# A change to a kernel

A Trainium2 kernel in raw Bass for eight cores. Each change is traced through the code before it is run; then its result is given, and at the end why.

## The inputs

From the reference program:

~~~python
D_MODEL = 1024
BATCH = 8
SEQ = 4096
DEPTH = 2
D_MIX = D_MODEL
D_A = D_MIX // 2
D_B = D_MIX - D_A
CHUNK = 128
H_A = 4
HD_A = D_A // H_A
H_B = 4
HD_B = D_B // H_B
CONV_W = 31
D_FF = 4 * D_MODEL
IN_COLS = 2 * D_A + 2 * D_B
EPS = 1e-6
def setup_inputs(seed: int = 0) -> dict:
    key = jax.random.key(seed)
    ks = jax.random.split(key, 20)
    f32 = jnp.float32
    nrm = lambda k, shape, scale: jax.random.normal(k, shape, f32) * scale
    return {
        "x": jax.random.normal(ks[0], (BATCH, SEQ, D_MODEL), f32),
        "norm1_g": 1.0 + nrm(ks[1], (DEPTH, D_MODEL), 0.05),
        "w_in": nrm(ks[2], (DEPTH, D_MODEL, IN_COLS), D_MODEL ** -0.5),
        "sgu_ln_g": 1.0 + nrm(ks[3], (DEPTH, D_A), 0.05),
        "sgu_ln_b": nrm(ks[4], (DEPTH, D_A), 0.02),
        "sgu_w": nrm(ks[5], (DEPTH, H_A, CHUNK, CHUNK), CHUNK ** -0.5),
        "sgu_b": 1.0 + nrm(ks[6], (DEPTH, H_A, CHUNK), 0.1),
        "conv_w": nrm(ks[7], (DEPTH, CONV_W, D_B), CONV_W ** -0.5),
        "conv_b": nrm(ks[8], (DEPTH, D_B), 0.02),
        "conv_ln_g": 1.0 + nrm(ks[9], (DEPTH, D_B), 0.05),
        "conv_ln_b": nrm(ks[10], (DEPTH, D_B), 0.02),
        "w_out": nrm(ks[11], (DEPTH, D_MIX, D_MODEL), D_MIX ** -0.5),
        "norm2_g": 1.0 + nrm(ks[12], (DEPTH, D_MODEL), 0.05),
        "w_ff1": nrm(ks[13], (DEPTH, D_MODEL, D_FF), D_MODEL ** -0.5),
        "w_ff2": nrm(ks[14], (DEPTH, D_FF, D_MODEL), D_FF ** -0.5),
        "final_g": 1.0 + nrm(ks[15], (D_MODEL,), 0.05),
    }
~~~

## The kernel

This version passes the check below. Parts that the changes do not touch are left out, as marked.

~~~python
import numpy as np
from contextlib import ExitStack
import concourse.bass as bass
import concourse.mybir as mybir
from concourse.bass_utils import run_bass_kernel_spmd
F32 = mybir.dt.float32
BF16 = mybir.dt.bfloat16
AF = mybir.ActivationFunctionType
ALU = mybir.AluOpType
AX = mybir.AxisListType
D = 1024
T = 4096
# ... lines 13 to 22 left out
PH = 8
CH = 16
GA = 128 // CH
# ... lines 26 to 29 left out
O_G1, O_G2, O_GF, O_SLG, O_SLB, O_CB, O_CG, O_CBE = 0, 16, 32, 40, 48, 56, 120, 184
NPV = 248
T_WS, T_BIAS = 0, 1024
NPT = 2048
# ... lines 34 to 42 left out
    def up(self, name, *key, by=1):
        self.count[name] = self.count.get(name, 0) + by
        self.noted[(name,) + key] = self.count[name]
        return self.sem(name), by
    def at(self, name, *key):
        v = self.noted[(name,) + key] if self.strict else self.noted.get((name,) + key, 1)
        return self.sem(name), v
# ... lines 50 to 52 left out
    def wait_ge(self, sem, value):
        if self.seen.get(sem.name, 0) < value:
            self.e.wait_ge(sem, value)
            self.seen[sem.name] = value
def build_pass(noted, place, strict):
# ... lines 58 to 64 left out
    pt_d = nc.dram_tensor("pt", [128, NPT], F32, kind="ExternalInput").ap()
# ... lines 66 to 73 left out
    sb = lambda name, shape, dt: st.enter_context(nc.sbuf_tensor(name, shape, dt))
    XR = sb("X", [128, 3, 8, 512], F32)
    H = sb("H", [128, 8, TP], BF16)
    U = sb("U", [128, 4, TP], BF16)
    VF = sb("VF", [128, 16, 512], BF16)
    GPC = sb("GP", [128, 4, GA, HALO + NM], BF16)
    W = sb("W", [128, NSLOT, 8, 512], BF16)
    RT = sb("RT", [128, 4, 512], F32)
    NSD = sb("NSD", [128, 2, 512], F32)
    SQN = sb("SQN", [128, 8, 512], BF16)
    TAIL = sb("TAIL", [128, 2, 4, GA, HALO], BF16)
    PV = sb("PV", [128, NPV], F32)
    TAPS = sb("TAPS", [128, 64, NS], BF16)
    MASK = sb("MASK", [128, CH], BF16)
# ... lines 88 to 90 left out
    ONESJ = sb("ONESJ", [128, 128], BF16)
    NEGJ = sb("NEGJ", [128, 128], BF16)
    CBS = sb("CBS", [128, 8], F32)
# ... lines 94 to 101 left out
    up, at = ev.up, ev.at
# ... lines 103 to 105 left out
    pvc = lambda off, i: PV[:, off + i: off + i + 1]
# ... lines 107 to 110 left out
    NJF = VF_f32[:, NPT:NPT + 128]
    WMN = VF[:].rearrange("p a b -> p (a b)")[:, 2 * NPT + 256:2 * NPT + 256 + 1024]
    RTB = RT[:].rearrange("p a b -> p (a b)").bitcast(BF16)
# ... lines 114 to 117 left out
    chunked = lambda ap: ap.rearrange("p (n j c) -> p n j c", j=PH, n=4)
# ... lines 119 to 125 left out
    xflat16 = lambda k: xflat(k).bitcast(BF16)
    taps_of = lambda s, gi: xflat16(tslot(s, gi))[:, 0:5120]
    csq_of = lambda s, gi: xflat16(tslot(s, gi))[:, 5120:7168]
    cs_of = lambda s, gi: xflat16(tslot(s, gi))[:, 7168:7424]
    mean_of = lambda s, gi: xflat(tslot(s, gi))[:, 3712:3968]
# ... lines 131 to 138 stand in the diff
    r_w1 = lambda t, q, k: (6 if t < 2 else 24) + 4 * q + k
# ... lines 140 to 146 stand in the diff
            return ("ps_wo", s, t, 4 * k + 3)
        q, k = divmod(k - 2, 4)
        return ("ps_ff1", s, q, t, 4 * k + 3) if k < 2 else ("ps_ff2", s, q, t, 4 * (k - 2) + 3)
    def slot_free(s, r):
        g = NREQ * s + r - NSLOT
        return slot_left(*divmod(g, NREQ)) if g >= 0 else None
# ... lines 153 to 160 left out
    def norm_in(kind, s, t, dc):
        if kind == "n1":
# ... lines 163 to 167 left out
    carried = lambda s, t: ("n1", s + 1, t) if s % 2 == 0 else ("nf", s, t)
    last_before_v = lambda s: ("nf", s - 1, 3) if s == 2 else ("n1", s, 3)
    def tensor_program():
# ... lines 171 to 173 left out
        turn = {"banks": [0], "i": 0}
        norms = []
        def banks(*bs):
            turn["banks"], turn["i"] = bs, 0
        def take(ps_event, emptied, b=None):
            if b is None:
                b = turn["banks"][turn["i"] % len(turn["banks"])]
# ... lines 181 to 186 left out
        def norm_sum(kind, s, t):
            place["norm_no", kind, s, t] = len(norms)
            place["norm", len(norms)] = (kind, s, t)
            norms.append((kind, s, t))
            b = take(("ps_ss", kind, s, t), ("ln", kind, s, t))
            for dc in range(8):
                pe.wait_ge(*at("sq", kind, s, t, dc))
                ins = mm(bank(b), lhsT=ONESB[:], rhs=SQN[:, dc, :], start=(dc == 0), stop=(dc == 7))
            ins.then_inc(*up("ps_ss", kind, s, t))
        def weight_ready(s, r, quarter=None):
            if s == 0 and r < 2:
                pe.wait_ge(*at("wq%d_%d" % (r, quarter)))
# ... lines 199 to 205 stand in the diff
                    pe.wait_ge(*at("h", "n1", s, t, dc))
                    ins = mm(bank(b), lhsT=W[:, slot(r), dc, gi * 128:(gi + 1) * 128], rhs=H[:, dc, tsl(t)],
                             start=(dc == 0), stop=(dc == 7))
                ins.then_inc(*up(nm, s, t, gi))
        def conv(s, gi):
# ... lines 211 to 215 left out
            for a in range(GA):
# ... lines 217 to 225 left out
        def center(s, gi):
            b = take(("ps_mean", s, gi), ("mean", s, gi))
            pe.wait_ge(*at("cs", s, gi))
            mm(bank(b)[:, 0:NM], lhsT=NEGJ[:], rhs=cs_of(s, gi), start=True, stop=True).then_inc(*up("ps_mean", s, gi))
        def var(s, gi):
            b = take(("ps_var", s, gi), ("cln", s, gi))
            pe.wait_ge(*at("csq", s, gi))
            for a in range(GA):
                ins = mm(bank(b)[:, 0:NM], lhsT=ONESJ[:], rhs=csq_of(s, gi)[:, a * NM:(a + 1) * NM], start=(a == 0), stop=(a == GA - 1))
            ins.then_inc(*up("ps_var", s, gi))
        def v(s, n):
            b = take(("ps_v", s, n), ("gv", s, n))
            weight_ready(s, R_V)
            for dc in range(8):
                pe.wait_ge(*at("h", "n1", s, n // 4, dc))
                ins = mm(bank(b), lhsT=H[:, dc, n * 128:(n + 1) * 128], rhs=W[:, slot(R_V), dc, :], start=(dc == 0), stop=(dc == 7))
            ins.then_inc(*up("ps_v", s, n))
        def u(s, t, h):
            b = take(("ps_u", s, t, h), ("u", s, t, h))
            weight_ready(s, R_U)
            for dc in range(8):
                ins = mm(bank(b), lhsT=W[:, slot(R_U), dc, h * 128:(h + 1) * 128], rhs=H[:, dc, tsl(t)],
                         start=(dc == 0), stop=(dc == 7))
            ins.then_inc(*up("ps_u", s, t, h))
        def sgu(s, h, cg):
            b = take(("ps_sgu", s, h, cg), ("sgb", s, h, cg))
            pe.wait_ge(*at("wm"))
            for i in range(4):
                pe.wait_ge(*at("vn", s, cg * 4 + i))
                ins = mm(bank(b)[:, i * 128:(i + 1) * 128], lhsT=VN[:, cg * 4 + i, h * 128:(h + 1) * 128],
                         rhs=WM[:, (s % 2) * 4 + h, :], start=True, stop=True)
            ins.then_inc(*up("ps_sgu", s, h, cg))
        def wout(s, t, dco, b, kcs, first=True, last=True):
            r = r_wo(t, dco // 4)
            weight_ready(s, r)
            for kc in kcs:
# ... lines 262 to 267 left out
                ins = mm(bank(b), lhsT=W[:, slot(r), kc, (dco % 4) * 128:(dco % 4 + 1) * 128], rhs=rhs,
                         start=(first and kc == kcs[0]), stop=(last and kc == kcs[-1]))
# ... lines 270 to 286 left out
                ins = mm(bank(b), lhsT=W[:, slot(r), hc, (dco % 4) * 128:(dco % 4 + 1) * 128], rhs=Fb[:, t % 2, hc, :],
                         start=(hc == 0), stop=(hc == 7))
            ins.then_inc(*up("ps_ff2", s, q, t, dco))
        banks(0, 1, 2, 3, 4, 5, 6, 7)
# ... lines 291 to 359 stand in the diff
                ta, tb = 2 * blk, 2 * blk + 1
                if blk == 0:
                    held = {}
                    for dco in range(6):
                        held[dco] = take(("ps_wo", s, 0, dco), ("xo", s, 0, dco))
                        wout(s, 0, dco, held[dco], (4, 5, 6), last=False)
                    for dco in range(8):
                        if dco < 6:
                            wout(s, 0, dco, held[dco], (0, 1, 2, 3, 7), first=False)
                        else:
                            wout(s, 0, dco, take(("ps_wo", s, 0, dco), ("xo", s, 0, dco)), (4, 5, 6, 0, 1, 2, 3, 7))
                else:
                    for dco in range(8):
                        wout(s, ta, dco, take(("ps_wo", s, ta, dco), ("xo", s, ta, dco)), range(8))
                        if dco == 1:
                            norm_sum(*carried(s, 1))
                for dco in range(8):
                    wout(s, tb, dco, take(("ps_wo", s, tb, dco), ("xo", s, tb, dco)), range(8))
                    if dco == 1:
                        norm_sum("n2", s, ta)
                for q in range(3):
                    for hc in range(8):
                        ff1(s, q, ta, hc)
                        if q == 0 and hc == 1:
                            norm_sum("n2", s, tb)
# ... lines 385 to 388 left out
                    for dco in range(8):
                        ff2(s, q, tb, dco)
                        if s == 1 and blk == 1 and dco == 0:
                            norm_sum("n1", 2, q)
# ... lines 393 to 396 left out
                for hc in range(8):
                    ff1(s, 3, tb, hc)
                    if hc == 1:
                        norm_sum(*carried(s, ta))
                for dco in range(8):
                    ff2(s, 3, tb, dco)
                    if s == 1 and blk == 1 and dco == 5:
                        norm_sum("n1", 2, 3)
        norm_sum("nf", NSTEP - 1, 3)
    def vector_program():
        dve = Engine(nc.vector)
        vec = nc.vector
        def h_op(kind, s, t, dc):
            dve.wait_ge(*at("rstd", kind, s, t))
            dve.wait_ge(*at(*norm_x(kind, s, t, dc)))
            out, x, ns = H[:, dc, tsl(t)], norm_in(kind, s, t, dc), NSD[:, place["norm_no", kind, s, t] % 2, :]
            if kind == "n2":
                dve.wait_ge(*at("ps_v", s, 4 * t + 3))
                dve.wait_ge(*at("ps_u", s, t, 3))
            elif s > 0:
                dve.wait_ge(*at("ps_ff1", s - 1, 3, t, 7))
            vec.scalar_tensor_tensor(out=out, in0=x, scalar=pvc(O_G1 if kind == "n1" else O_G2, (s % 2) * 8 + dc), in1=ns,
                                     op0=ALU.mult, op1=ALU.mult).then_inc(*up("h", kind, s, t, dc))
        def final_op(s, t, dc):
            dve.wait_ge(*at("rstd", "nf", s, t))
            dve.wait_ge(*at("xf", s, 3, t, dc))
            no = place["norm_no", "nf", s, t]
            x = norm_in("nf", s, t, dc)
            vec.scalar_tensor_tensor(out=x, in0=x, scalar=pvc(O_GF, dc), in1=NSD[:, no % 2, :],
                                     op0=ALU.mult, op1=ALU.mult).then_inc(*up("fin", s, t, dc))
        def carry_op(s, t, dc):
            if s % 2 == 0:
                h_op("n1", s + 1, t, dc)
            else:
                final_op(s, t, dc)
        def glu(s, t, gi):
            dve.wait_ge(*at("sig", s, t, gi))
            dve.wait_ge(*at("ps_val", s, t, gi))
# ... lines 435 to 441 stand in the diff
            out = GPC[:, :, :, 0:HALO]
            if s < 2:
                ins = vec.memset(out, 0.0)
            else:
                dve.wait_ge(*at("tail", s - 2, 3))
                ins = vec.tensor_copy(out=out, in_=TAIL[:, s % 2])
            ins.then_inc(*up("gp_halo", s))
        def reduce(s, gi):
            dve.wait_ge(*at("ps_conv", s, gi))
            if gi >= 2:
                dve.wait_ge(*at("ps_mean", s, gi - 2))
            vec.tensor_reduce(out=cs_of(s, gi), in_=bank(4, 4).rearrange("p (a m) -> p m a", a=GA), op=ALU.add,
                              axis=AX.X).then_inc(*up("cs", s, gi))
            if s < 2:
                dve.wait_ge(*at("gp_in%d" % gi, s))
                vec.tensor_copy(out=TAIL[:, s % 2, gi], in_=GPC[:, gi, :, NM:NM + HALO]).then_inc(*up("tail", s, gi))
        def evac(s, gi):
            dve.wait_ge(*at("mean", s, gi))
            if gi >= 2:
                dve.wait_ge(*at("silu", s, gi - 2))
            elif s % 2 == 1:
                dve.wait_ge(*at("xs2_0", s - 1))
                dve.wait_ge(*at("xs2_1", s - 1))
                dve.wait_ge(*at("h", "n1", s, 2, 7))
            elif s > 0:
                dve.wait_ge(*at("out2_0", s - 1))
                dve.wait_ge(*at("out2_1", s - 1))
            else:
                dve.wait_ge(*at("const", "cbc"))
            for a in range(GA):
                i = ((s % 2) * 4 + gi) * GA + a
                vec.scalar_tensor_tensor(out=cc(gi)[:, a * NM:(a + 1) * NM], in0=bank(4 + a // 2)[:, (a % 2) * NM:(a % 2 + 1) * NM],
                                         scalar=CBC[:, i:i + 1], in1=mean_of(s, gi), op0=ALU.add, op1=ALU.add
                                         ).then_inc(*up("cev", s, gi, a))
        def norm_c(s, gi):
            c3 = cc(gi).rearrange("p (a m) -> p a m", a=GA)
            dve.wait_ge(*at("crs", s, gi))
            dve.wait_ge(*at("csq", s, gi))
            vec.tensor_tensor(out=c3, in0=c3, in1=mean_of(s, gi).unsqueeze(1).to_broadcast([128, GA, NM]), op=ALU.mult
                              ).then_inc(*up("cn", s, gi))
        def v_stat(s, n):
            dve.wait_ge(*at("gv", s, n))
            vec.bn_stats(out=ST[:, n, :], in_=gv(n)).then_inc(*up("st", s, n))
            dve.wait_ge(*at("st", s, n))
            if s > 0:
                dve.wait_ge(*at("sdv", s - 1, n // 4))
            vec.bn_aggr(out=MV[:, n, :], in_=ST[:, n, :]).then_inc(*up("mv", s, n))
        def v_norm(s, n):
            dve.wait_ge(*at("rv", s, n // 4))
            if s > 0:
                dve.wait_ge(*at("ps_ff2", s - 1, 3, 3, 7))
            else:
                dve.wait_ge(*at("const", "add1"))
                dve.wait_ge(*at("wm_out"))
            vec.tensor_scalar(out=VN[:, n, :], in0=gv(n), scalar1=MV[:, n, 0:1], scalar2=RV[:, n:n + 1],
                              op0=ALU.subtract, op1=ALU.mult).then_inc(*up("vn", s, n))
        def sgu(s, h, cg):
            lh = (s % 2) * 4 + h
            dve.wait_ge(*at("ps_sgu", s, h, cg))
            dve.wait_ge(*at("sp_out%d" % h, s))
            vec.scalar_tensor_tensor(
                out=U[:, h, tsl(cg)].rearrange("p (i c) -> p i c", i=4),
                in0=bank(place["ps_sgu", s, h, cg]).rearrange("p (i c) -> p i c", i=4), scalar=pvc(O_SLG, lh),
                in1=ADD[:, lh, :].unsqueeze(1).to_broadcast([128, 4, 128]),
                op0=ALU.mult, op1=ALU.add).then_inc(*up("sgb", s, h, cg))
        def mix(s, t, h):
            dve.wait_ge(*at("u", s, t, h))
            dve.wait_ge(*at("sgb", s, h, t))
            a = U[:, h, tsl(t)]
            vec.tensor_tensor(out=a, in0=a, in1=ug(t, h), op=ALU.mult).then_inc(*up("mix_a", s, t, h))
        def tap_build(s):
            if s == 0:
                dve.wait_ge(*at("h", "n1", 0, 1, 7))
            dve.wait_ge(*at("taps"))
            dve.wait_ge(*at("mask"))
            for k in range(2):
                emit_taps(vec, s, 0, k).then_inc(*up("tap_dve", s, 0, k))
        def wout(s, t, dco):
# ... lines 520 to 522 left out
            vec.tensor_tensor(out=x, in0=bank(place["ps_wo", s, t, dco]), in1=x, op=ALU.add).then_inc(*up("xo", s, t, dco))
        def ff1(s, q, t, hc):
# ... lines 525 to 527 left out
            elif t >= 2:
# ... lines 529 to 531 left out
            vec.tensor_tensor(out=Fb[:, t % 2, hc, :], in0=bank(place["ps_ff1", s, q, t, hc]), in1=RT[:, relu_no(s, q, t, hc) % 4, :],
                              op=ALU.mult).then_inc(*up("f", s, q, t, hc))
        def ff2(s, q, t, dco):
# ... lines 535 to 541 left out
            vec.tensor_tensor(out=x, in0=bank(place["ps_ff2", s, q, t, dco]), in1=x, op=ALU.add).then_inc(*up("xf", s, q, t, dco))
        vec.memset(ONESB[:], 1.0).then_inc(*up("const", "onesb0"))
        vec.memset(EPSC[:], EPS).then_inc(*up("const", "onesb"))
        dve.wait_ge(*at("pv"))
        for dc in range(8):
            h_op("n1", 0, 0, dc)
# ... lines 548 to 581 stand in the diff
                                  in0=PV[:, O_CB:O_CB + 64].rearrange("p (g a) -> p g a", a=GA),
# ... lines 583 to 641 stand in the diff
                ta, tb = 2 * blk, 2 * blk + 1
                for dco in range(8):
                    wout(s, ta, dco)
                    if blk == 1 and dco == 2:
                        for dc in range(8):
                            carry_op(s, 1, dc)
                for dco in range(8):
                    wout(s, tb, dco)
                    if dco == 2:
                        for dc in range(8):
                            h_op("n2", s, ta, dc)
                for q in range(3):
                    for hc in range(8):
                        ff1(s, q, ta, hc)
                        if q == 0 and 2 <= hc < 6:
                            h_op("n2", s, tb, 2 * hc - 4)
                            h_op("n2", s, tb, 2 * hc - 3)
# ... lines 659 to 662 left out
                    for dco in range(8):
                        ff2(s, q, tb, dco)
                        if s == 1 and blk == 1 and q < 2:
                            h_op("n1", 2, q, dco)
                for hc in range(8):
                    ff1(s, 3, ta, hc)
                for dco in range(8):
                    ff2(s, 3, ta, dco)
                    if s == 1 and blk == 1:
                        h_op("n1", 2, 2, dco)
# ... lines 673 to 679 left out
        for dc in range(8):
            final_op(NSTEP - 1, 3, dc)
    def scalar_program():
# ... lines 683 to 692 left out
        def rstd(kind, s, t):
            no = place["norm_no", kind, s, t]
            ns = NSD[:, no % 2, :]
            act.wait_ge(*at("ps_ss", kind, s, t))
            if no > 1:
                act.wait_ge(*at(*norm_left(*place["norm", no - 2])))
            activation(out=ns, in_=bank(place["ps_ss", kind, s, t]), func=AF.Ln, bias=EPSC[:], scale=1.0 / D
                       ).then_inc(*up("ln", kind, s, t))
            act.wait_ge(*at("ln", kind, s, t))
            activation(out=ns, in_=ns, func=AF.Exp, scale=-0.5).then_inc(*up("rstd", kind, s, t))
        def squares(kind, s, t):
# ... lines 704 to 714 stand in the diff
                       ).then_inc(*up("sig", s, t, gi))
        def mean(s, gi):
            act.wait_ge(*at("ps_mean", s, gi))
            if gi >= 2:
                act.wait_ge(*at("cn", s, gi - 2))
            activation(out=mean_of(s, gi), in_=bank(place["ps_mean", s, gi])[:, 0:NM], func=AF.Identity
                       ).then_inc(*up("mean", s, gi))
        def square(s, gi):
            act.wait_ge(*at("cev", s, gi, GA - 1))
            if gi >= 2:
                act.wait_ge(*at("ps_var", s, gi - 2))
            activation(out=csq_of(s, gi), in_=cc(gi), func=AF.Square).then_inc(*up("csq", s, gi))
        def var_ln(s, gi):
            act.wait_ge(*at("ps_var", s, gi))
            activation(out=mean_of(s, gi), in_=bank(place["ps_var", s, gi])[:, 0:NM], func=AF.Ln, bias=EPSC[:], scale=1.0 / 128.0
                       ).then_inc(*up("cln", s, gi))
        def var_exp(s, gi):
            act.wait_ge(*at("cln", s, gi))
            activation(out=mean_of(s, gi), in_=mean_of(s, gi), func=AF.Exp, scale=-0.5).then_inc(*up("crs", s, gi))
# ... lines 734 to 743 left out
        def silu(s, gi):
            act.wait_ge(*at("cn", s, gi))
            act.wait_ge(*at("ps_conv", s, gi))
            if s < 2:
                act.wait_ge(*at("tail", s, gi))
            for a in range(GA):
                i = ((s % 2) * 4 + gi) * GA + a
                activation(out=GPC[:, gi, a, HALO:HALO + NM], in_=cc(gi)[:, a * NM:(a + 1) * NM], func=AF.Silu,
                           bias=pvc(O_CBE, i), scale=pvc(O_CG, i)
                           ).then_inc(*(up("silu", s, gi) if a == GA - 1 else up("silu_a", s, gi, a)))
        def v(s, n):
            act.wait_ge(*at("ps_v", s, n))
            if n >= 4:
                act.wait_ge(*at("vn", s, n - 4))
            else:
                act.wait_ge(*at("ps_ss", *last_before_v(s)))
            activation(out=gv(n), in_=bank(place["ps_v", s, n]), func=AF.Gelu).then_inc(*up("gv", s, n))
        def u(s, t, h):
            act.wait_ge(*at("ps_u", s, t, h))
            if t < 2:
                act.wait_ge(*at("glu", s, 3, 3))
            else:
                act.wait_ge(*at("mix_a", s, t - 2, h))
            activation(out=ug(t, h), in_=bank(place["ps_u", s, t, h]), func=AF.Gelu).then_inc(*up("u", s, t, h))
        def relu(s, q, t, hc):
# ... lines 769 to 772 left out
            else:
                blk, k = divmod(r % 128 - 4, 64)
                act.wait_ge(*at("f", s, k // 16, 2 * blk + (k // 8) % 2, k % 8))
            activation(out=RT[:, r % 4, :], in_=bank(place["ps_ff1", s, q, t, hc]), func=AF.Relu
                       ).then_inc(*up("relu", s, q, t, hc))
        squares("n1", 0, 0)
        act.wait_ge(*at("const", "onesb"))
        act.wait_ge(*at("pv"))
# ... lines 781 to 852 stand in the diff
                ta, tb = 2 * blk, 2 * blk + 1
                if blk == 1:
                    rstd(*carried(s, 1))
                squares("n2", s, ta)
                rstd("n2", s, ta)
                squares("n2", s, tb)
                for q in range(3):
                    for hc in range(8):
                        relu(s, q, ta, hc)
                        if q == 0 and hc == 1:
                            rstd("n2", s, tb)
                    for hc in range(8):
                        relu(s, q, tb, hc)
                    if s == 1 and blk == 1:
                        squares("n1", 2, q)
                        rstd("n1", 2, q)
                for hc in range(8):
                    relu(s, 3, ta, hc)
                squares(*carried(s, ta))
                for hc in range(8):
                    relu(s, 3, tb, hc)
                    if hc == 1:
                        rstd(*carried(s, ta))
                if s == 1 and blk == 1:
                    squares("n1", 2, 3)
                    rstd("n1", 2, 3)
                squares(*carried(s, tb))
        rstd("nf", NSTEP - 1, 3)
    def emit_taps(engine, s, gi, k):
        lg = ((s % 2) * 4 + gi) * GA
        return engine.tensor_tensor(
            out=taps_of(s, gi)[:, k * 2560:(k + 1) * 2560].rearrange("p (q c j) -> p q c j", c=CH, j=PH),
            in0=TAPS[:, lg + 4 * k:lg + 4 * k + 4, :].rearrange("p a (q j) -> p (a q) j", j=PH).unsqueeze(2).to_broadcast([128, 20, CH, PH]),
            in1=MASK[:].unsqueeze(1).unsqueeze(3).to_broadcast([128, 20, CH, PH]), op=ALU.mult)
    def gpsimd_program():
        pool = Engine(nc.gpsimd)
        gp = nc.gpsimd
        def fill(s, r):
            l, free = s % 2, slot_free(s, r)
            if r < 4:
                cg = {0: 2, 1: 3, 2: 1, 3: 0}[r]
                src = w_in[l * D:(l + 1) * D, cg * 512:(cg + 1) * 512]
            else:
# ... lines 896 to 898 left out
                else:
                    q, k = divmod(k - 2, 4)
# ... lines 901 to 908 left out
        def fill_quarters():
            for q in range(4):
                for r, cg in ((0, 2), (1, 3)):
                    src = w_in[0:D, cg * 512 + q * 128:cg * 512 + (q + 1) * 128].rearrange("(kc p) c -> p kc c", p=128)
                    gp.dma_start(out=W[:, r, :, q * 128:(q + 1) * 128], in_=src).then_inc(*up("wq%d_%d" % (r, q), by=16))
        def tap_build(s, gi):
# ... lines 915 to 917 left out
            elif s == 0:
                pool.wait_ge(*at("h", "n1", 0, 3, 7))
            else:
                for hf in range(2):
                    pool.wait_ge(*at("xs%d_%d" % ((1, 3)[gi], hf), 0))
                pool.wait_ge(*at("h", "n1", 1, (1, 3)[gi], 7))
# ... lines 924 to 932 left out
        gp.affine_select(out=MASK[:], in_=MASK[:], pattern=[[-PH, CH]], compare_op=ALU.is_ge, fill=0.0, base=0,
                         channel_multiplier=1).then_inc(*up("mask0", 1))
        pool.wait_ge(*at("mask0", 1))
        gp.affine_select(out=MASK[:], in_=MASK[:], pattern=[[PH, CH]], compare_op=ALU.is_ge, fill=0.0, base=PH - 1,
                         channel_multiplier=-1).then_inc(*up("mask"))
        gp.dma_start(out=TAPS[:].rearrange("p a s -> p (a s)"), in_=tp_d).then_inc(*up("taps", by=16))
        gp.memset(ONESJ[:], 0.0).then_inc(*up("onesj", 0))
        for k in range(CH):
            pool.wait_ge(*at("onesj", k))
            oj = ONESJ[:].rearrange("p (c j) -> p c j", j=PH)
            gp.affine_select(out=oj, in_=oj, pattern=[[0, CH], [-1, PH]], compare_op=ALU.not_equal, fill=1.0, base=-PH * k,
                             channel_multiplier=1).then_inc(*up("onesj", k + 1))
        pool.wait_ge(*at("pt"))
# ... lines 946 to 948 left out
        for s in range(NSTEP):
            for r in range(NREQ):
                if s == 0 and r < 5:
                    continue
                if s < 2 and r == 5:
                    for gi in range(1, 4):
                        tap_build(s, gi)
# ... lines 956 to 958 left out
    def sync_program():
# ... lines 960 to 964 left out
        def x_first(t):
            for dc in range(8):
                if t == 3:
                    sp.wait_ge(*at("h", "n1", 0, 0, dc))
                dma(out=XR[:, xfirst(0, t), dc, :], in_=xT[dc * 128:(dc + 1) * 128, x_cols(0, t)]
                    ).then_inc(*up("xl%d_%d" % (t, dc), by=16))
        def x_next(t):
            for hf in range(2):
                sp.wait_ge(*(at("out1_%d" % hf, 1) if t == 0 else at("h", "n1", 2, t - 1, 4 * hf + 3)))
                dma(out=XR[:, 1, 4 * hf:4 * hf + 4, :], in_=by_dc(xT)[:, 4 * hf:4 * hf + 4, x_cols(2, t)]
                    ).then_inc(*up("nl%d" % hf, 2, t, by=16))
        def x_residual(s, t):
# ... lines 977 to 981 left out
            elif t == 2:
                sp.wait_ge(*at("silu", s, 2))
                sp.wait_ge(*at("silu", s, 3))
            elif s % 2 == 0:
                sp.wait_ge(*at("h", "n1", s + 1, 0, 7))
# ... lines 987 to 1001 left out
        def spread_out(s, gi):
            sp.wait_ge(*at("glu", s, 3, gi))
            if s > 0:
                sp.wait_ge(*at("gp_in%d" % gi, s - 1))
            dma(out=spd[gi], in_=U[:, gi, :]).then_inc(*up("sp_out%d" % gi, s, by=16))
        def by_partition(t):
            return t.rearrange("(a c) (j m) -> (c j) a m", a=GA, j=PH)
        def spread_in(s, gi):
            sp.wait_ge(*at("sp_out%d" % gi, s))
            if s > 0:
                sp.wait_ge(*at("ps_wo", s - 1, 3, 7))
            dma(out=GPC[:, gi, :, HALO:HALO + NM], in_=by_partition(spd[gi])).then_inc(*up("gp_in%d" % gi, s, by=16))
        def gather_out(s, gi):
            sp.wait_ge(*at("silu", s, gi))
# ... lines 1016 to 1026 left out
        def tap_load(s, gi):
# ... lines 1028 to 1031 left out
            elif s == 2 and gi == 0:
                sp.wait_ge(*at("h", "n1", 2, 3, 7))
            else:
# ... lines 1035 to 1037 left out
                if s == 3:
                    sp.wait_ge(*at("h", "n1", 3, t, 7))
# ... lines 1040 to 1042 left out
        dma(out=PV[:], in_=pv_d).then_inc(*up("pv", by=16))
        x_first(1)
        x_first(2)
        dma(out=PT, in_=pt_d).then_inc(*up("pt", by=16))
# ... lines 1047 to 1053 left out
        for s in range(NSTEP):
# ... lines 1055 to 1059 left out
            for gi in range(2):
                spread_out(s, gi)
                spread_in(s, gi)
            if s == 2:
                store(1, 3)
            tap_load(s, 1)
            tap_keep(s, 0)
            tap_load(s, 2)
# ... lines 1068 to 1077 stand in the diff
            gather_in(s, 1)
            tap_keep(s, 3)
            x_residual(s, 0)
            gather_out(s, 2)
            gather_in(s, 2)
# ... lines 1083 to 1118 left out
def prep_shared(inp):
# ... lines 1120 to 1126 left out
    def per_channel(a):
        return np.repeat(f(a).reshape(64, CH).T, PH, axis=0)
    pv[:, O_CB:O_CB + 64] = per_channel(inp["conv_b"])
# ... lines 1130 to 1133 left out
    pt = np.zeros((128, NPT), np.float32)
    pt[:, T_WS:T_WS + 1024] = position(f(inp["sgu_w"]).transpose(3, 0, 1, 2).reshape(128, 8, 128)).reshape(128, 1024)
    pt[:, T_BIAS:T_BIAS + 1024] = np.broadcast_to(position(f(inp["sgu_b"]).reshape(8, 128)).reshape(1, 1024), (128, 1024))
    cw = f(inp["conv_w"]).reshape(2, KW, 32, CH)
    tp = np.zeros((CH, PH, 64, NS), np.float32)
    for j in range(PH):
        tp[:, j, :, j:j + KW] = cw[:, ::-1].transpose(3, 0, 2, 1).reshape(CH, 64, KW)
    return {
# ... lines 1142 to 1146 left out
        "pt": pt,
# ... lines 1148 to 1168 left out
~~~

## The check

Each version is built for the chip and then run in the instruction-level simulator with its race detector on. The run must end, and the outputs must be finite and agree with the reference within bounds. A version can fail by a data race, a semaphore race, a deadlock, NaN or inf, wrong values, a read of memory that it has not written, or a refusal by the build. The simulator fills memory that was never written with NaN and refuses most reads of bytes that still belong to an earlier tile.

## Change 1, to the kernel above

~~~diff
--- before.py
+++ after.py
@@ -131,8 +131,15 @@
     cc = lambda gi: xflat(2)[:, (gi % 2) * 2048:(gi % 2 + 1) * 2048]
     def relu_no(s, q, t, hc):
         return (((s * 2 + t // 2) * 4 + q) * 2 + t % 2) * 8 + hc
-    def gate_no(t, gi):
-        return t * 4 + gi if t < 2 else 8 + 2 * gi + t - 2
+    def gate_order(s):
+        if s == 0:
+            return ([(t, gi) for t in range(2) for gi in range(4)] + [(2, 0), (3, 0), (2, 1), (3, 1), (2, 2)],
+                    [(3, 2), (2, 3)], [(3, 3)])
+        return ([(0, 0), (1, 0), (2, 0), (0, 1), (1, 1), (2, 1), (3, 0), (3, 1), (0, 2), (1, 2), (2, 2)],
+                [(3, 2), (0, 3), (1, 3)], [(2, 3), (3, 3)])
+    gates = lambda s: [x for part in gate_order(s) for x in part]
+    gate_no = lambda s, t, gi: gates(s).index((t, gi))
+    first_sums = {1: 1, 4: 2, 7: 3}
     slot = lambda r: r % NSLOT
     R_VAL, R_GATE, R_V, R_U = 0, 1, 2, 3
     r_wo = lambda t, og: (4 if t < 2 else 22) + og
@@ -140,7 +147,7 @@
     r_w2 = lambda t, q, k: (8 if t < 2 else 26) + 4 * q + k
     def slot_left(s, r):
         if r < 4:
-            return (("ps_val", s, 3, 3), ("ps_gate", s, 3, 3), ("ps_v", s, 15), ("ps_u", s, 3, 3))[r]
+            return (("ps_val", s, *gates(s)[-1]), ("ps_gate", s, *gates(s)[-1]), ("ps_v", s, 15), ("ps_u", s, 3, 3))[r]
         b, k = divmod(r - 4, 18)
         t = 2 * b + 1
         if k < 2:
@@ -199,7 +206,7 @@
             else:
                 pe.wait_ge(*at("w%d" % slot(r), s, r))
         def glu(s, t, gi):
-            for nm, r, done in (("ps_val", R_VAL, ("glu", s, t, gi)), ("ps_gate", R_GATE, ("sig", s, t, gi))):
+            for nm, r, done in (("ps_gate", R_GATE, ("sig", s, t, gi)), ("ps_val", R_VAL, ("glu", s, t, gi))):
                 b = take((nm, s, t, gi), done)
                 weight_ready(s, r, gi)
                 for dc in range(8):
@@ -291,69 +298,61 @@
         pe.wait_ge(*at("const", "onesb"))
         norm_sum("n1", 0, 0)
         for s in range(NSTEP):
-            for t in range(2):
-                for gi in range(4):
-                    glu(s, t, gi)
-                    if s == 0 and (t, gi) in ((0, 1), (1, 0), (1, 3)):
-                        norm_sum("n1", 0, {(0, 1): 1, (1, 0): 2, (1, 3): 3}[t, gi])
-                    if s > 0 and (t, gi) == (0, 0):
-                        norm_sum(*carried(s - 1, 3))
-            for gi in range(2):
-                glu(s, 2, gi)
-                glu(s, 3, gi)
+            first, second, third = gate_order(s)
+            for i, (t, gi) in enumerate(first):
+                glu(s, t, gi)
+                if s == 0 and i in first_sums:
+                    norm_sum("n1", 0, first_sums[i])
+                if s > 0 and i == 0:
+                    norm_sum(*carried(s - 1, 3))
             banks(0, 1, 2, 3)
-            for n in range(4):
-                v(s, n)
             if s == 0:
                 pe.wait_ge(*at("const", "cbs"))
                 b = take(("ps_cb",), ("const", "cbc"))
                 mm(bank(b)[:, 0:8], lhsT=NJF, rhs=CBS[:], start=True, stop=True).then_inc(*up("ps_cb"))
             conv(s, 0)
-            glu(s, 2, 2)
-            center(s, 0)
-            glu(s, 3, 2)
+            for i, (t, gi) in enumerate(second):
+                glu(s, t, gi)
+                if i == 0:
+                    center(s, 0)
+            var(s, 0)
+            conv(s, 1)
+            for i, (t, gi) in enumerate(third):
+                glu(s, t, gi)
+                if i == 0:
+                    center(s, 1)
+            for n in range(4):
+                v(s, n)
+            conv(s, 2)
+            var(s, 1)
             if s == 0:
                 pe.wait_ge(*at("wm"))
                 for l in range(2):
                     b = take(("ps_ws", l), ("const", "add%d" % l))
                     mm(bank(b), lhsT=ONESB[:], rhs=WM[:, l * 4:l * 4 + 4, :].rearrange("p a t -> p (a t)"),
                        start=True, stop=True).then_inc(*up("ps_ws", l))
-            for n in range(4, 8):
+            for n in range(4, 12):
                 v(s, n)
-            var(s, 0)
-            conv(s, 1)
-            glu(s, 2, 3)
-            center(s, 1)
-            glu(s, 3, 3)
-            for n in range(8, 12):
-                v(s, n)
-            var(s, 1)
-            for h in range(4):
-                sgu(s, h, 0)
-            conv(s, 2)
-            v(s, 12)
-            v(s, 13)
-            center(s, 2)
-            v(s, 14)
-            v(s, 15)
-            for h in range(4):
-                sgu(s, h, 1)
+                if n == 5:
+                    center(s, 2)
             conv(s, 3)
             var(s, 2)
-            u(s, 0, 0)
-            u(s, 0, 1)
-            center(s, 3)
-            u(s, 0, 2)
-            u(s, 0, 3)
+            for n in range(12, 16):
+                v(s, n)
+                if n == 13:
+                    center(s, 3)
+            for cg in range(2):
+                for h in range(4):
+                    sgu(s, h, cg)
+            var(s, 3)
+            banks(4, 5, 6, 7, 0, 1, 2, 3)
             for h in range(4):
                 sgu(s, h, 2)
             for h in range(4):
-                u(s, 1, h)
-            var(s, 3)
+                u(s, 0, h)
             for h in range(4):
                 sgu(s, h, 3)
-            banks(4, 5, 6, 7, 0, 1, 2, 3)
-            for t in range(2, 4):
+            for t in range(1, 4):
                 for h in range(4):
                     u(s, t, h)
             for blk in range(2):
@@ -435,7 +434,7 @@
             if s > 0:
                 dve.wait_ge(*at("ps_wo", s - 1, 3, 7))
             vec.tensor_tensor(out=phased(U[:, gi, :], t), in0=chunked(bank(place["ps_val", s, t, gi])),
-                              in1=chunked(RT[:, gate_no(t, gi) % 4, :]), op=ALU.mult).then_inc(*up("glu", s, t, gi))
+                              in1=chunked(RT[:, gate_no(s, t, gi) % 4, :]), op=ALU.mult).then_inc(*up("glu", s, t, gi))
         def halo(s):
             if s > 0:
                 dve.wait_ge(*at("ps_wo", s - 1, 3, 7))
@@ -548,34 +547,33 @@
         for s in range(NSTEP):
             l = s % 2
             halo(s)
-            for t in range(2):
-                for gi in range(4):
-                    glu(s, t, gi)
-                    if s == 0:
-                        for dc in (2 * gi, 2 * gi + 1):
-                            h_op("n1", 0, t + 1, dc)
-                    elif s == 2:
-                        h_op("n1", 2, 3, 4 * t + gi)
-                        if t == 1:
-                            final_op(1, 3, 2 * gi)
-                            final_op(1, 3, 2 * gi + 1)
-                    else:
-                        h_op("n1", s, 3, 4 * t + gi)
-            if s == 0:
-                for dc in range(8):
-                    h_op("n1", 0, 3, dc)
-                dve.wait_ge(*at("onesj", CH))
-                vec.tensor_scalar(out=NEGJ[:], in0=ONESJ[:], scalar1=-1.0 / 128, scalar2=None, op0=ALU.mult).then_inc(*up("const", "negj"))
-                vec.tensor_scalar(out=NJF, in0=ONESJ[:], scalar1=-1.0 / 128, scalar2=None, op0=ALU.mult).then_inc(*up("const", "njf"))
-                vec.tensor_reduce(out=CBS[:], in_=PV[:, O_CB:O_CB + 64].rearrange("p (g a) -> p g a", a=GA), op=ALU.add,
-                                  axis=AX.X).then_inc(*up("const", "cbs"))
-            for gi in range(2):
-                glu(s, 2, gi)
-                glu(s, 3, gi)
-            if s < 1:
-                tap_build(s)
-            for n in range(4):
-                v_stat(s, n)
+            first, second, third = gate_order(s)
+            for i, (t, gi) in enumerate(first):
+                glu(s, t, gi)
+                if s == 0 and i < 8:
+                    for dc in (2 * i % 8, 2 * i % 8 + 1):
+                        h_op("n1", 0, 1 + i // 4, dc)
+                elif s == 0 and i == 8:
+                    for dc in range(8):
+                        h_op("n1", 0, 3, dc)
+                    vec.tensor_reduce(out=CBS[:], in_=PV[:, O_CB:O_CB + 64].rearrange("p (g a) -> p g a", a=GA), op=ALU.add,
+                                      axis=AX.X).then_inc(*up("const", "cbs"))
+                    dve.wait_ge(*at("onesj", CH))
+                    vec.tensor_scalar(out=NEGJ[:], in0=ONESJ[:], scalar1=-1.0 / 128, scalar2=None, op0=ALU.mult
+                                      ).then_inc(*up("const", "negj"))
+                    vec.tensor_scalar(out=NJF, in0=ONESJ[:], scalar1=-1.0 / 128, scalar2=None, op0=ALU.mult
+                                      ).then_inc(*up("const", "njf"))
+                elif s == 0 and i == 10:
+                    tap_build(0)
+                elif s == 2 and i < 8:
+                    for dc in (2 * i % 8, 2 * i % 8 + 1):
+                        if i < 4:
+                            h_op("n1", 2, 3, dc)
+                        else:
+                            final_op(1, 3, dc)
+                elif s % 2 == 1 and 0 < i < 5:
+                    for dc in (2 * i - 2, 2 * i - 1):
+                        h_op("n1", s, 3, dc)
             if s == 0:
                 dve.wait_ge(*at("ps_cb"))
                 vec.tensor_tensor(out=CBC[:].rearrange("p (g a) -> p g a", a=GA),
@@ -583,59 +581,57 @@
                                   in1=bank(place["ps_cb",])[:, 0:8].unsqueeze(2).to_broadcast([128, 8, GA]), op=ALU.add
                                   ).then_inc(*up("const", "cbc"))
             reduce(s, 0)
-            glu(s, 2, 2)
-            if s > 0:
-                for n in range(4):
-                    v_norm(s, n)
-            evac(s, 0)
-            glu(s, 3, 2)
+            for i, (t, gi) in enumerate(second):
+                glu(s, t, gi)
+                if i == 0:
+                    evac(s, 0)
+            norm_c(s, 0)
+            reduce(s, 1)
+            for i, (t, gi) in enumerate(third):
+                glu(s, t, gi)
+                if i == 0:
+                    evac(s, 1)
+            for n in range(4):
+                v_stat(s, n)
+            reduce(s, 2)
             if s == 0:
-                dve.wait_ge(*at("pt"))
                 for lh in range(8):
                     dve.wait_ge(*at("ps_ws", lh // 4))
                     vec.scalar_tensor_tensor(out=ADD[:, lh, :], in0=bank(place["ps_ws", lh // 4])[:, (lh % 4) * 128:(lh % 4 + 1) * 128],
                                              scalar=pvc(O_SLB, lh), in1=PT[:, T_BIAS + lh * 128:T_BIAS + (lh + 1) * 128],
                                              op0=ALU.mult, op1=ALU.add
                                              ).then_inc(*up("const", "add%d" % (lh // 4) if lh % 4 == 3 else "add_%d" % lh))
-                for n in range(4):
-                    v_norm(s, n)
+            for n in range(4):
+                v_norm(s, n)
+            norm_c(s, 1)
+            evac(s, 2)
             for n in range(4, 8):
                 v_stat(s, n)
-            norm_c(s, 0)
-            reduce(s, 1)
             for n in range(4, 8):
                 v_norm(s, n)
-            glu(s, 2, 3)
-            evac(s, 1)
-            glu(s, 3, 3)
             for n in range(8, 12):
                 v_stat(s, n)
+            reduce(s, 3)
+            for n in range(8, 12):
+                v_norm(s, n)
+            evac(s, 3)
+            norm_c(s, 2)
             for h in range(4):
                 sgu(s, h, 0)
-            norm_c(s, 1)
-            reduce(s, 2)
-            for n in range(8, 12):
-                v_norm(s, n)
-            evac(s, 2)
             for n in range(12, 16):
                 v_stat(s, n)
             for h in range(4):
                 sgu(s, h, 1)
             for n in range(12, 16):
                 v_norm(s, n)
-            reduce(s, 3)
-            norm_c(s, 2)
-            evac(s, 3)
+            norm_c(s, 3)
+            for h in range(4):
+                sgu(s, h, 2)
             for h in range(4):
                 mix(s, 0, h)
             for h in range(4):
-                sgu(s, h, 2)
-            for h in range(4):
-                mix(s, 1, h)
-            norm_c(s, 3)
-            for h in range(4):
                 sgu(s, h, 3)
-            for t in range(2, 4):
+            for t in range(1, 4):
                 for h in range(4):
                     mix(s, t, h)
             for blk in range(2):
@@ -704,11 +700,10 @@
             for dc in range(8):
                 sq(kind, s, t, dc)
         def sigmoid(s, t, gi):
-            i = gate_no(t, gi)
+            i = gate_no(s, t, gi)
             act.wait_ge(*at("ps_gate", s, t, gi))
             if i >= 4:
-                t0, g0 = divmod(i - 4, 4) if i - 4 < 8 else (2 + i % 2, (i - 12) // 2)
-                act.wait_ge(*at("glu", s, t0, g0))
+                act.wait_ge(*at("glu", s, *gates(s)[i - 4]))
             elif s > 0:
                 act.wait_ge(*at("f", s - 1, 3, 3, 7))
             activation(out=RT[:, i % 4, :], in_=bank(place["ps_gate", s, t, gi]), func=AF.Sigmoid
@@ -781,72 +776,62 @@
         rstd("n1", 0, 0)
         squares("n1", 0, 1)
         for s in range(NSTEP):
-            for t in range(2):
-                for gi in range(4):
-                    sigmoid(s, t, gi)
-                    if s == 0 and (t, gi) in ((0, 1), (1, 0), (1, 3)):
-                        k = {(0, 1): 1, (1, 0): 2, (1, 3): 3}[t, gi]
-                        rstd("n1", 0, k)
-                        if k < 3:
-                            squares("n1", 0, k + 1)
-                    if s > 0 and (t, gi) == (0, 0):
-                        rstd(*carried(s - 1, 3))
-            for gi in range(2):
-                sigmoid(s, 2, gi)
-                sigmoid(s, 3, gi)
+            first, second, third = gate_order(s)
+            for i, (t, gi) in enumerate(first):
+                sigmoid(s, t, gi)
+                if s == 0 and i in first_sums:
+                    rstd("n1", 0, first_sums[i])
+                    if first_sums[i] < 3:
+                        squares("n1", 0, first_sums[i] + 1)
+                if s > 0 and i == 0:
+                    rstd(*carried(s - 1, 3))
+            for i, (t, gi) in enumerate(second):
+                sigmoid(s, t, gi)
+                if i == 0:
+                    mean(s, 0)
+            square(s, 0)
+            var_ln(s, 0)
+            var_exp(s, 0)
+            for i, (t, gi) in enumerate(third):
+                sigmoid(s, t, gi)
+                if i == 0:
+                    mean(s, 1)
+            silu(s, 0)
+            square(s, 1)
             for n in range(4):
                 v(s, n)
             v_ln(s, 0)
             v_exp(s, 0)
-            sigmoid(s, 2, 2)
-            mean(s, 0)
-            sigmoid(s, 3, 2)
+            var_ln(s, 1)
+            var_exp(s, 1)
             v(s, 4)
             v(s, 5)
-            square(s, 0)
+            mean(s, 2)
             v(s, 6)
             v(s, 7)
+            square(s, 2)
             v_ln(s, 1)
-            var_ln(s, 0)
             v_exp(s, 1)
-            var_exp(s, 0)
-            silu(s, 0)
-            sigmoid(s, 2, 3)
-            mean(s, 1)
-            sigmoid(s, 3, 3)
-            v(s, 8)
-            v(s, 9)
-            square(s, 1)
-            v(s, 10)
-            v(s, 11)
+            for n in range(8, 12):
+                v(s, n)
+            silu(s, 1)
             v_ln(s, 2)
-            var_ln(s, 1)
             v_exp(s, 2)
-            var_exp(s, 1)
-            silu(s, 1)
+            var_ln(s, 2)
+            var_exp(s, 2)
             v(s, 12)
             v(s, 13)
-            mean(s, 2)
+            mean(s, 3)
             v(s, 14)
             v(s, 15)
-            square(s, 2)
+            square(s, 3)
             v_ln(s, 3)
             v_exp(s, 3)
-            var_ln(s, 2)
-            var_exp(s, 2)
-            u(s, 0, 0)
-            u(s, 0, 1)
-            mean(s, 3)
-            u(s, 0, 2)
-            u(s, 0, 3)
-            silu(s, 2)
-            square(s, 3)
-            for h in range(4):
-                u(s, 1, h)
             var_ln(s, 3)
             var_exp(s, 3)
+            silu(s, 2)
             silu(s, 3)
-            for t in range(2, 4):
+            for t in range(4):
                 for h in range(4):
                     u(s, t, h)
             for blk in range(2):
@@ -1068,10 +1053,10 @@
             spread_out(s, 2)
             spread_in(s, 2)
             tap_keep(s, 1)
+            spread_out(s, 3)
             gather_out(s, 0)
+            spread_in(s, 3)
             gather_in(s, 0)
-            spread_out(s, 3)
-            spread_in(s, 3)
             tap_keep(s, 2)
             tap_load(s, 3)
             gather_out(s, 1)
~~~

### Trace

1. The hunks, in order.
 - `gate_order(s)`, `gates`, `gate_no(s, t, gi)` and `first_sums` replace the fixed gate numbering (RT slots).
 - `slot_left` names the last glu through `gates(s)[-1]`.
 - PE `glu` issues the gate product before the value product.
 - The PE step body is reordered: glu parts, `ps_cb`, conv, center, var, v, sgu, u, and the point of `banks(4, ...)`.
 - DVE `glu` uses the new RT index.
 - The DVE step body is reordered. The h_op, CBS, NEGJ, NJF and tap_build work moves inside the glu loop, and `dve.wait_ge(*at("pt"))` goes.
 - ACT `sigmoid` waits through `gates`, and its step body is reordered.
 - SP issues `spread_out(s, 3)` before `gather_out(s, 0)`.

2. Is every (t, gi) made exactly once? For s = 0 the parts hold 13 + 2 + 1 = 16, the last four being (2,2), (3,2), (2,3), (3,3). For s > 0 they hold 11 + 3 + 2 = 16. In both, (3, gi) is the last for its gi, so `spread_out` waiting on `at("glu", s, 3, gi)` covers the four writes of U. The last entry is (3,3), which agrees with `slot_left` and with the wait in `u` for t < 2. Covered.

3. RT slots: sigmoid i writes slot i % 4 after `glu` of `gates(s)[i - 4]`. For i = 4 that is entry 0, for i = 9 entry 5, for i = 15 entry 11. DVE reads with the same `gate_no`. The slot reuse is ordered.

4. Is H ready for each glu? With s = 0, i = 0..7 gives h_op t = 1 + i // 4 and dc = 2i % 8, as in the old loop. At i = 8 tile 3 is made, before entry 9, which is (3,0). For odd s, i = 1..4 gives dc 0..7 of tile 3, and the first t = 3 entry is i = 6. For s = 2, i = 0..3 makes tile 3 and i = 4..7 the final ops dc 0..7. `rstd(*carried(s - 1, 3))` follows sigmoid 0. No cycle forms.

5. Gate before value: each keeps its own `take` event, "sig" or "glu". ACT needs only `ps_gate`, DVE needs both. Closed.

6. The removed `pt` wait: ADD reads PT[:, T_BIAS...] on DVE. DVE waits `ps_ws`; PE issues that after `at("wm")`; the pool passes `pool.wait_ge(*at("pt"))` before the lines (left out) that follow it. WM's content can come only from `sgu_w`, which travels in `pt`, so the chain pt, pool, wm, PE, DVE holds as far as printed.

7. The constants on DVE. The old order was NEGJ, NJF, CBS, with increments `const` negj, njf, cbs. The new order at i == 8 is: `vec.tensor_reduce(out=CBS[:], ...).then_inc(*up("const", "cbs"))`, then `dve.wait_ge(*at("onesj", CH))`, then NEGJ with "negj", then `vec.tensor_scalar(out=NJF, ...)` with "njf". Counts on `const`: onesb0 = 1, onesb = 2, cbs = 3, negj = 4, njf = 5.

8. The consumer on PE: `pe.wait_ge(*at("const", "cbs"))`, then `mm(bank(b)[:, 0:8], lhsT=NJF, rhs=CBS[:], ...)`. In the old order the cbs wait was for 5 and covered njf. Now it is for 3, and NJF is written by increment 5. Does another wait of PE before that matmul cover it?

9. The glu matmuls of t = 3 wait on `h n1 0 3 7`, which DVE issues before cbs, so that does not cover NJF. Bank turns, counting takes from 0 over 8 banks: norm_sum 0 takes 0; glu 0 takes 1, 2; glu 1 takes 3, 4; sum 1 takes 5; glu 2 takes 6, 7; glu 3 takes 8, 9; glu 4 takes 10, 11; sum 2 takes 12; glu 5 to 7 take 13 to 18; sum 3 takes 19; glu 8 takes 20, 21; glu 9 takes 22, 23; glu 10 takes 24, 25; glu 11 takes 26, 27; glu 12 takes 28, 29. The latest DVE event in these turns is take 29 on bank 5, freed by take 21, the value bank of glu 8. DVE does glu 8 before the i == 8 block.

10. `ps_cb` itself, after `banks(0, 1, 2, 3)`, takes bank 0, last held by take 24, the gate of glu 10, whose event is ("sig", 0, 2, 1). The bookkeeping inside `take` is left out, but its second argument is the event that empties the bank. ACT's sigmoid 10 waited on glu of entry 6, also before the block; no earlier sigmoid waits on a later one. Bank 7 (take 23, the value of glu 9) would bring an event after njf, but conv, which uses banks 4 to 7, comes after the `ps_cb` matmul. So nothing orders DVE's NJF write before PE's read. The Trainium skill's overview says engines run in parallel and synchronise only through semaphores.

11. In time, PE runs glu 9 to 12, about 64 matmuls of 512 columns, between tile 3 of H becoming ready and the NJF read, while DVE needs only a few short instructions, provided `onesj` is done. The value read is then likely correct and no NaN is expected; the fault is the missing order, which a race detector is made to report.

12. NEGJ: `center` waits on `cs`, incremented by `reduce` on DVE after "negj", so NEGJ is covered. CBC waits on `ps_cb`, and evac on "cbc" covers its readers.

13. NJF overwritten later: NJF lies in VF at bf16 columns 4096 to 4351. `v_norm` at s = 0 waits on "add1", issued on DVE after it waited on `ps_cb`. That reuse is ordered.

14. Conv pipeline: conv 1 follows center 0 and var 0; ACT does mean 0, square 0, var_ln 0. DVE does reduce 0, evac 0, norm_c 0, reduce 1. evac 2 waits on silu 0, which ACT issues after mean 1; reduce 2 waits on `ps_mean` 0. The last round is evac 3 after silu 1, square 3, var 3, norm_c 3, silu 3. No cycle appears in the printed lines.

15. SGU and banks: cg 0 and 1 use banks 0 to 3 through `take`; cg 2 starts on bank 4 after conv 3, whose banks are freed by `cev`. sgu 0 on DVE precedes v_stat 12 to 15, and PE and ACT produce v 12 to 15 before needing cg 2. Closed.

16. SP: `spread_out(s, 3)` waits on glu (3,3), which does not depend on `gather_out(s, 0)`; moving it earlier suits conv 3. The tap_keep waits are left out.

17. Weighing: the only open fault is NJF, unordered on every schedule because the cbs wait at 3 precedes increments 4 and 5. Wrong values or NaN would need DVE to be very late. The forecast is a data race on NJF between the DVE `tensor_scalar` and the PE `ps_cb` matmul.

Verdict before the run: it fails with a data race (chance of passing: 6 in 100).

### Result

The version failed with a data race.

~~~text
RaceCondition: Single-core race (core 0)
READ(VF) without proper synchronization with prior op WRITE(VF) which is DVE instruction #47, but this READ is only synchronized with DVE instructions through #45.
Prior Instruction I-15287 : DVE TensorScalarPtr out=[dt.float32@VF_set+2048:[[4096, 128], [1, 128]]] in=[dt.bfloat16@ONESJ_set:[[128, 128], [1, 128]], -0.0078125] op0=AluOpType.mult reverse0=False op1=AluOpType.bypass reverse1=False apply_transpose=False is_tensor_scalar_addr=False is_scalar_tensor_tensor=False is_tensor_tensor_scan=False negate_second_output=False  update:S[s_const]++1
Current Instruction I-380 :  PE Matmult out=[dt.float32@ps_set:[[4096, 128], [1, 8]]] in=[dt.float32@CBS_set:[[8, 128], [1, 8]], dt.float32@VF_set+2048:[[4096, 128], [1, 128]]] start_tensor_calc=True stop_tensor_calc=True tile_size=(128, 128) tile_position=(0, 0)  update:S[s_ps_cb]++1
~~~

## Trying a fix

Steps 7 to 10 found this: I-380, the PE `ps_cb` matmul, reads VF_set+2048, which is NJF, ordered only through DVE #45 (CBS, count 3); I-15287 is #47 (count 5). PE must wait for "njf"; this also covers CBS and keeps the new DVE order.

~~~diff
--- before.py
+++ after.py
@@ -308,5 +308,5 @@
             banks(0, 1, 2, 3)
             if s == 0:
-                pe.wait_ge(*at("const", "cbs"))
+                pe.wait_ge(*at("const", "njf"))
                 b = take(("ps_cb",), ("const", "cbc"))
                 mm(bank(b)[:, 0:8], lhsT=NJF, rhs=CBS[:], start=True, stop=True).then_inc(*up("ps_cb"))
~~~

DVE alone raises `const`, in order, so a wait for 5 covers CBS at 3, NEGJ at 4 and NJF at 5. The next increment, "cbc", follows `ps_cb`, so it cannot race with the wait. No cycle forms: the three writes need only tile 3 of H, PV and `onesj`, and none waits for `ps_cb`. The remaining risk is a second fault in the reordered steps that the first one hid, likely in the left-out tap or residual waits. Chance of passing: 85 in 100.

The patched version passed the check.

The run confirms that a wait for 5 orders NJF before the `ps_cb` read, and it showed no second fault; it was not run on a chip. The patch cures the fault and gives up no part of the change. The forecast's "need only tile 3 of H, PV and `onesj`" is too narrow: the three writes also stand on DVE behind `glu` of entries 0 to 8. Its worry about tap or residual waits was a guess at left-out lines.

## Why change 1 failed

The deciding rule is in the Trainium skill's overview: engines are unsynchronised, and only a semaphore orders one behind another. Where one engine's compute instructions raise a semaphore, as DVE's raise `const`, a wait for a count covers that engine's compute issued up to that count and nothing after it.

Before the change these lines were safe because the reduce into CBS stood last of the three, so the wait for "cbs" took in NJF too, though it does not name it.

A chip has the same missing order: if DVE is held up, for instance at `dve.wait_ge(*at("onesj", CH))`, PE can multiply by bytes not yet written (not run).

The trace in hindsight. The forecast of a data race on NJF was right. Steps 7 and 8 decided it, and they hold: the awaited count fell while that of njf rose. Steps 9 and 10 hold as far as printed: no bank turn covers NJF.

Steps 6, 10, 13, 14, 15 and 16 lean on left-out lines (the pool code after the `pt` wait, `take`, where VN and gv lie, the conv body, the tap_keep waits). Step 11 is a guess about timing, not run. The patched version still leaves out the `pt` wait and keeps the gate orders, the early reduce into CBS and the `spread_out(s, 3)` move, so those doubts are settled for the simulator only.

To carry over. When instructions that increment one counting semaphore are reordered, recount each wait on it and list everything its consumer reads: a wait named after one producer may have covered others only because they were issued before it.
